# A change to a kernel

A Trainium2 kernel in raw Bass. Each change is traced through the code before it is run; then its result is given, and at the end why.

## The inputs

From the reference program:

~~~python
D_MODEL = 2048
BATCH = 1
SEQ = 256
DEPTH = 2
PLE_DIM = 256
POOL_EXPAND = 2
E_POOL = POOL_EXPAND * D_MODEL
POOL_WINDOWS = (2, 4, 8, 16)
N_POOL_GROUPS = len(POOL_WINDOWS)
G_POOL = E_POOL // N_POOL_GROUPS
N_HEADS = D_MODEL // 128
Q_RANK = 512
KV_RANK = 512
NOPE_DIM = 128
ROPE_DIM = 64
V_DIM = 128
QK_DIM = NOPE_DIM + ROPE_DIM
E_MLA = N_HEADS * V_DIM
ROPE_THETA = 10000.0
Q_BLOCK = 128
SM_SCALE = QK_DIM ** -0.5
NEG_INF = -1e30
EPS = 1e-6
N_POOL_LAYERS = (DEPTH + 1) // 2
N_MLA_LAYERS = DEPTH // 2
MLA_IN_DIM = Q_RANK + KV_RANK + ROPE_DIM + E_MLA
DEPTH_2 = 1
MEM_LEN = 256
HEAD_DIM = 64
A_WIDTH = 3 * D_MODEL // 8
A_HEADS = A_WIDTH // HEAD_DIM
A_PATTERNS = ((128, 1), (512, 4), (2048, 16))
B_WIDTH = D_MODEL // 4
B_HEADS = B_WIDTH // HEAD_DIM
BLOCK_Q = 128
C_HEADS = 4
C_VW = 3 * D_MODEL // 8
C_DV = C_VW // C_HEADS
C_DK = C_DV // 2
C_KW = C_HEADS * C_DK
C_GATE_RANK = 16
C_GATE_TAU = 16.0
C_CHUNK = 64
MIX_WIDTH = A_WIDTH + B_WIDTH + C_VW
def setup_inputs(seed=0):
    out = dict(first_inputs(seed))
    for name, value in second_inputs(seed + 1).items():
        if name != "x":
            out[name + "_2"] = value
    return out
def setup_inputs(seed=0):
    import zlib
    import numpy as np
    out = dict(_drawn_inputs(seed))
    spreads = {}
    factors = {'pool_scale': 2.949,
     'mla_q_norm': 4.87,
     'mla_kv_norm': 3.716,
     'ple_norm': 8.0,
     'mem_norm_2': 8.0,
     'f_bias_2': 64.0,
     'c_gate_b_2': 7.554,
     'c_norm_2': 5.779,
     'norm_cross_2': 8.0,
     'conv_b_2': 38.233,
     'norm_ffn_2': 8.0}
    for name, (base, spread) in spreads.items():
        noise = np.random.default_rng([zlib.crc32(name.encode()), seed]).standard_normal(out[name].shape)
        drawn = base * np.exp(spread * noise) if base else spread * noise
        out[name] = __import__('jax').numpy.asarray(drawn.astype(out[name].dtype))
    for name, factor in factors.items():
        out[name] = (out[name] * factor).astype(out[name].dtype)
    return out
~~~

## The kernel

This version passes the check below. Parts that the changes do not touch are left out, as marked.

~~~python
import math
from contextlib import ExitStack, contextmanager
import numpy as np
import concourse.bass as bass
from concourse import mybir
F32, F32R, I32 = mybir.dt.float32, mybir.dt.float32r, mybir.dt.int32
ACT = mybir.ActivationFunctionType
ALU = mybir.AluOpType
AXX = mybir.AxisListType.X
D = 2048
T = 256
KT = D // 128
NCH = D // 512
# ... lines 14 to 19 left out
A_W, B_W, C_KW, C_VW = 768, 512, 384, 768
A_H, B_H, C_H, C_DK, C_DV = 12, 8, 4, 96, 192
Z_W = 3 * A_W + 3 * B_W + B_H + 2 * C_KW + 2 * C_VW + 16
Z_QA, Z_KA, Z_VA = 0, A_W, 2 * A_W
Z_QB, Z_KB, Z_VB = 3 * A_W, 3 * A_W + B_W, 3 * A_W + 2 * B_W
Z_FL = 3 * A_W + 3 * B_W
# ... lines 26 to 32 left out
BUCKETS, MAX_DIST = 32, 2048
MASKED = -1e30
RAW, RING, LEAD = 8, 4, 3
LINEARS = [("pool", 160, 24), ("pool_out", 64, 4), ("proj0", 4, 4), ("gate0", 32, 4), ("mla_in", 49, 7), ("uq", 12, 6),
# ... lines 37 to 39 left out
CHUNKS_END = {n: sum(c for _, _, c in LINEARS[:k + 1]) for k, (n, _, _) in enumerate(LINEARS)}
TOTAL_UNITS = UNITS_END["down"]
GAIN_TILES = [
# ... lines 43 to 47 left out
GAIN = {name: 128 * t + sum(n for _, n in tile[:k]) for t, tile in enumerate(GAIN_TILES) for k, (name, _) in enumerate(tile)}
def shape_constants():
# ... lines 50 to 76 left out
    masks = [np.eye(128, dtype=bool)]
    for size in (128, 64, 32, 16, 8, 4, 2):
        mid = b // size * size + size // 2
        decay.append(((b >= mid) & (a >= mid) & (a <= b)) | ((b < mid) & (a > b) & (a < mid)))
        masks.append((a // size == b // size) & (b % size >= size // 2) & (a % size < size // 2))
    decay = np.stack(decay, 1).astype(np.float32).reshape(128, 9 * 128)
    masks = np.stack(masks, 1).astype(np.float32).reshape(128, 8 * 128)
# ... lines 84 to 90 stand in the diff
    def at(self, name, k=0):
        v = self.n.get(name, 0) + k
        return self.reg * self.per[name] + v if self.reg is not None and self.per.get(name) else v
    def add(self, name, k=1):
        self.n[name] = self.n.get(name, 0) + k
    @contextmanager
    def loop(self, reg, turns, **per):
        begin = dict(self.n)
        self.reg, self.per = reg, per
        yield
        got = {k: v - begin.get(k, 0) for k, v in self.n.items() if v != begin.get(k, 0)}
        assert got == {k: v for k, v in per.items() if v}, f"loop counts {got}, said {per}"
        for k, v in got.items():
            self.n[k] = begin.get(k, 0) + turns * v
        self.reg, self.per = None, {}
def units_of(nkt, width=512):
# ... lines 107 to 110 left out
def build(nc, a, out):
# ... lines 112 to 114 left out
    def S(name):
        if name not in sems:
            sems[name] = ctx.enter_context(nc.semaphore(name))
        return sems[name]
    base = (nc.sbuf_base + 63) // 64 * 64
    limit = nc.sbuf_usable_end
    def at(name, off, shape, dt=F32):
        size = int(np.prod(shape[1:])) * 4
        assert base + off + size <= limit, (name, base + off + size - limit)
        return nc.alloc_sbuf_tensor_at(name, shape, dt, offset=base + off)[:]
# ... lines 125 to 129 left out
    raw = fixed("raw", [128, RAW, 1024])
    w_hi = fixed("w_hi", [128, RING, 1024], F32R)
    w_lo = fixed("w_lo", [128, RING, 1024], F32R)
# ... lines 133 to 136 left out
    junk = fixed("junk", [128, 512])
# ... lines 138 to 140 left out
    rstd = fixed("rstd", [128, 16, 2])
# ... lines 142 to 144 left out
    def arena(name, off, shape, dt=F32):
        return at(name, A0 + off, shape, dt)
    xh = arena("x_hi", 0, [128, KT, T], F32R)
    xl = arena("x_lo", 16384, [128, KT, T], F32R)
# ... lines 149 to 190 left out
    LG_ = [arena(f"logits{j}", 7680 * j + 5632, [128, 512]) for j in range(4)]
    assert 7680 * 4 <= 32768
    nmx = arena("neg_max", 30720, [128, 4, 2])
    psm = arena("prob_sum", 30752, [128, 4, 2])
    prc = arena("prob_scale", 30784, [128, 4, 2])
# ... lines 196 to 232 stand in the diff
    fgs = arena("ffn_gate", 109568, [128, 2, 512])
    fvs = arena("ffn_val", 113664, [128, 2, 512])
    fcv = arena("ffn_conv", 117760, [128, 4, T])
    fyl = arena("ffn_y_lo", 32768, [128, FKT, T], F32R)
# ... lines 237 to 239 left out
    ps = ctx.enter_context(nc.psum_tensor("ps", [128, 8, 512], F32))[:]
    def MM(s, tt):
        return ps[:, 2 * s + tt, :]
    def TB(b):
        return ps[:, 4 + b, :]
# ... lines 245 to 255 left out
    w_in2, w_out2 = weights(a["w_in_2"][0]), weights(a["w_out_2"][0])
# ... lines 257 to 260 left out
    WB = len(WINDOWS)
    def products(eng, linear, more=0):
        eng.wait_ge(S("w_used"), UNITS_END[linear] + RING + more)
    def evacuated(eng, linear):
# ... lines 265 to 270 stand in the diff
    def banks_read(eng, t):
        for b in range(4):
            eng.wait_ge(S(f"t_free{b}"), (t.n["bank"] - b + 3) // 4 + 1)
    def gated(eng, n, chunks=4):
        eng.wait_ge(S("gated"), 2 + 4 * n + chunks)
    AT = {"mla": 0, "a": 16, "b": 28, "cross": 36, "end": 40}
    def heads_done(eng, before):
        eng.wait_ge(S("at_done"), AT[before] + 4)
# ... lines 279 to 283 left out
    def load_gains(eng, tiles, sem):
        for n in tiles:
            at_row = 0
            for name, r in GAIN_TILES[n]:
                eng.dma_start(rows[at_row:at_row + r, n, :], vectors[name].rearrange("(r c) -> r c", c=128)).then_inc(S(sem), 16)
                at_row += r
    def over_heads(eng, t, heads, step, behind=0, **per_turn):
# ... lines 291 to 304 left out
    def _(sp):
        t = Tally()
        def unit(src, kts, width):
# ... lines 308 to 312 left out
            dst = raw[:, slot, 0:n].rearrange("p (k n) -> p k n", n=width)
            sp.dma_start(dst, src).then_inc(S(f"raw_full{slot}"), 16)
            t.add("unit")
        def chunk(w, nkt, col, width=512):
            for kts in units_of(nkt, width):
                unit(w[:, kts[0]:kts[-1] + 1, bass.ds(col, width)], kts, width)
        def load(dst, src, sem):
            sp.dma_start(dst, src).then_inc(S(sem), 16)
        for tt in range(2):
            load(h[:, tt, :], a["x"][0, tt * 128:(tt + 1) * 128, :], "h_in")
        load(band.rearrange("p w n -> p (w n)"), a["c_band"], "band_in")
        with sp.Fori(0, WB) as g, t.loop(g, WB, unit=UNITS_POOL):
# ... lines 325 to 331 left out
        with sp.Fori(0, 2) as g, t.loop(g, 2, unit=32):
            for c in range(2):
                chunk(w_pout, 32, g * 1024 + c * 512)
        def columns(w, col=0):
            with sp.Fori(0, 2) as g, t.loop(g, 2, unit=16):
                for c in range(2):
                    chunk(w, KT, g * 1024 + (c * 512 + col))
# ... lines 339 to 349 left out
        with sp.Fori(0, 2) as g, t.loop(g, 2, unit=8):
            for c in range(4):
                chunk(w_ukv, 4, g * 2048 + c * 512)
        columns(w_mout)
# ... lines 354 to 364 stand in the diff
        with sp.Fori(0, 10) as g, t.loop(g, 10, unit=16):
            chunk(w_up, KT, g * 512 + D_FF)
            chunk(w_up, KT, g * 512)
        chunk(w_up, KT, 5120 + D_FF, 384)
# ... lines 369 to 372 left out
        for c in range(2):
            sp.wait_ge(S("final"), c + 1)
            load(out[0, c * 128:(c + 1) * 128, :], fout[:, c, :], "out_done")
        sp.wait_ge(S("out_done"), 32)
    @block.tensor
    def _(pe):
        t = Tally()
        pe.sem_inc(S("w_used"), RING)
        def take_bank():
            b = t.n.get("bank", 0) % 4
            pe.wait_ge(S(f"t_free{b}"), t.at(f"bank{b}", 1))
            t.add("bank")
            t.add(f"bank{b}")
            return b
        def to_bank(src, f0, tiles=2):
# ... lines 388 to 393 left out
        def xpose(src, nkt, ready=None):
# ... lines 395 to 405 left out
        def chunk(xhi, xlo, nkt, width=512, ready=None):
# ... lines 407 to 409 left out
            for kts in units:
                slot = t.n.get("unit", 0) % RING
                pe.wait_ge(S("w_lo"), t.at("unit", RAW + 1))
                for n, k in enumerate(kts):
# ... lines 414 to 417 left out
                    for tt in range(2):
                        tok = slice(tt * 128, tt * 128 + 128)
                        dst = MM(s, tt)[:, 0:width]
# ... lines 421 to 428 left out
        def first_chunk(src, source_ready=None):
            first = t.n["bank"]
            def turn(g):
                if source_ready:
                    source_ready(g)
                to_bank(src, g * 256)
            def ready(k):
                if k % 2 == 0:
                    if k // 2 + 3 < KT // 2:
                        turn(k // 2 + 3)
                    n = first + k // 2
                    pe.wait_ge(S(f"t_free{n % 4}"), n // 4 + 2)
            for g in range(3):
                turn(g)
            chunk(xh, xl, KT, ready=ready)
        def linear(src, source_ready=None):
            first_chunk(src, source_ready)
            for _ in range(3):
                chunk(xh, xl, KT)
        def columns(xhi=xh, xlo=xl, nkt=KT, turns=2, ready=None):
            with pe.Fori(0, turns) as g, t.loop(g, turns, unit=2 * len(units_of(nkt)), chunk=2, set0=1, set1=1):
                for c in range(2):
                    chunk(xhi, xlo, nkt, ready=ready if c == 0 else None)
# ... lines 452 to 466 left out
        with pe.Fori(0, WB) as g, t.loop(g, WB, unit=UNITS_POOL, chunk=6, set0=3, set1=3, bank=8, bank0=2, bank1=2,
                                         bank2=2, bank3=2):
# ... lines 469 to 497 left out
        columns(yh, yl, 32, ready=lambda k: pe.wait_ge(S("y_lo"), k // 8 + 1) if k % 8 == 0 else None)
# ... lines 499 to 509 left out
        for tt in range(2):
# ... lines 511 to 518 left out
        with pe.Fori(0, 2) as g, t.loop(g, 2, unit=8, chunk=4, set0=2, set1=2):
            for c in range(4):
                chunk(klh, kll, 4, ready=ready_kv if c == 0 else None)
        def attention(heads, d, dv, v_src, keys0=128, pe_part=False, forget=False):
            def step(j, head):
# ... lines 524 to 552 left out
                if head(1) is not None:
                    s = slot(j, 1)
                    pe.wait_ge(S("at_TE"), t.at("at", j))
                    for q, (c0, nk) in enumerate(((0, keys0), (keys0, 256))):
                        dst, tok = ps[:, s, c0:c0 + nk], slice(q * 128, q * 128 + 128)
# ... lines 558 to 571 left out
        ready_ple = last_banks(1)
        linear(gm)
        layer_end(1, ready_ple)
# ... lines 575 to 606 stand in the diff
            for m, c0 in enumerate((Z_QC, Z_KC)):
                for tt in range(2):
                    last = pe.transpose(TB(b)[0:C_DK, m * 256 + tt * 128:m * 256 + tt * 128 + 128],
                                        z[:, tt, c0 + hd * C_DK:c0 + hd * C_DK + C_DK], ident)
            last.then_inc(S("t_full"), 1)
        def decay_sums(lv):
            s = lv % 2
            if lv >= 2:
                pe.wait_ge(S("gla_e"), lv - 1)
# ... lines 616 to 620 left out
        pe.wait_ge(S("gla_in"), 48)
        decay_sums(0)
        banks_read(pe, t)
        for tt in range(2):
# ... lines 625 to 628 left out
            last.then_inc(S("t_full"), 1)
        for lv in range(8):
            if lv < 7:
                decay_sums(lv + 1)
            pe.wait_ge(S("gla_s"), lv + 1)
            for tt in range(2 if lv else 1):
                b = take_bank()
# ... lines 636 to 642 stand in the diff
        for hd in range(C_H):
            v0, v1 = (z[:, tt, Z_VC + hd * C_DV:Z_VC + (hd + 1) * C_DV] for tt in range(2))
            pe.matmul(ps[:, hd, 0:C_DV], gat[:, 0, hd, :], v0, start=True, stop=True)
# ... lines 646 to 653 stand in the diff
        xpose(cot, 4)
        ready = last_banks(2)
        for c in range(NCH):
            chunk(xh, xl, 4, ready=ready if c == 0 else None)
        first_chunk(h, lambda g: chunk_out(pe, "co", g // 2))
        def to_features(src, width, s, v):
            pe.wait_ge(S(f"mm_free{s}"), v)
# ... lines 661 to 671 left out
        with pe.Fori(0, 9) as g, t.loop(g, 9, unit=16, chunk=2, set0=1, set1=1, bank=4, bank0=1, bank1=1, bank2=1, bank3=1):
# ... lines 673 to 682 left out
    def _(act):
        t = Tally()
        def hi(k):
            for _ in range(k):
                u = t.n.get("unit", 0)
                if t.reg is not None or u < TOTAL_UNITS:
                    slot = u % RAW
                    full = 16 * (u // RAW + 1)
                    act.wait_ge(S(f"raw_full{slot}"), t.reg * (t.per["unit"] * 16 // RAW) + full if t.reg is not None else full)
                    act.wait_ge(S("w_used"), t.at("unit", 1))
                    act.activation(w_hi[:, u % RING, :], raw[:, slot, :], ACT.Copy).then_inc(S("w_hi"), 1)
                t.add("unit")
        def chunk(units):
            hi(units)
            s = t.n.get("chunk", 0) % 2
            t.add("chunk")
            act.wait_ge(S("w_used"), t.at("unit", RING - LEAD))
            return s
        def skip(units):
            hi(units)
            t.add("chunk")
        def xpose_hi(dst, nkt, g0=None):
            for g in range(nkt // 2):
                act.wait_ge(S("t_full"), t.at("bank", 1))
# ... lines 707 to 709 left out
                else:
                    for k in range(2):
                        last = act.activation(dst[:, 2 * g + k, :], bank[:, k * 256:k * 256 + 256], ACT.Copy,
# ... lines 713 to 722 stand in the diff
                for c in range(NCH):
                    square(src[:, tt, c * 512:(c + 1) * 512], sums[:, slot, tt, c:c + 1])
            act.wait_ge(S("junk_written"), t.at("junk"))
            act.sem_inc(S(f"sums{slot}"), 1)
        def first_chunk(g0=None, src=None, slot=None):
            for g in range(KT // 2):
                xpose_hi(xh[:, 2 * g:2 * g + 2, :], 2, None if g0 is None else g0 + 2 * g)
                hi(1)
                if src is not None:
                    c, tt = g // 2, g % 2
                    square(src[:, tt, c * 512:(c + 1) * 512], sums[:, slot, tt, c:c + 1])
            if src is not None:
                act.wait_ge(S("junk_written"), t.at("junk"))
                act.sem_inc(S(f"sums{slot}"), 1)
                root(slot)
            s = t.n["chunk"] % 2
            t.add("chunk")
            act.wait_ge(S("w_used"), t.at("unit", RING - LEAD))
            if src is not None:
                act.wait_ge(S(f"rstd{slot}"), 1)
            return s
# ... lines 744 to 746 left out
        def read_out(s, dst, func=ACT.Copy, scale=None, width=512):
            for tt in range(2):
                last = act.activation(dst(tt), MM(s, tt)[:, 0:width], func, scale=1.0 if scale is None else rstd[:, scale, tt:tt + 1])
            last.then_inc(S(f"mm_free{s}"), 1)
# ... lines 751 to 772 left out
        with act.Fori(0, WB) as g, t.loop(g, WB, unit=UNITS_POOL, chunk=6, bank=8):
# ... lines 774 to 781 left out
            for c in range(2):
                for k2 in range(2):
                    b = t.n["bank"] % 4
                    act.wait_ge(S("t_full"), t.at("bank", 1))
                    for k in range(2):
                        f = c * 4 + 2 * k2 + k
                        last = act.activation(y32[:, bass.ds(g * 8 + f, 1), :].rearrange("p o n -> p (o n)"),
                                              TB(b)[:, k * 256:k * 256 + 256], ACT.Copy,
                                              scale=gain[:, bass.ds(g * 8 + (GAIN["pool_scale"] + f), 1)])
# ... lines 791 to 818 left out
        with act.Fori(0, 2) as g, t.loop(g, 2, unit=16, chunk=2):
# ... lines 820 to 833 left out
        with act.Fori(0, 2) as g, t.loop(g, 2, unit=8, chunk=4):
            for c in range(4):
                read_out(chunk(2), lambda tt: kv[:, tt, bass.ds(g * 2048 + c * 512, 512)], scale=5)
        def attention(heads, d, keys0=128, pe_part=False):
            def step(j, head):
# ... lines 839 to 843 left out
                if head(0) is not None:
# ... lines 845 to 848 left out
                    act.activation(QK[s][0:d], TB(s)[0:d, :].rearrange("p (m n) -> p m n", m=2), ACT.Copy).then_inc(S("at_TE"), 1)
                if head(2) is not None:
                    s = slot(j, 2)
                    act.wait_ge(S("at_L"), t.at("at", j - 1))
                    for q, (c0, n) in enumerate(((0, keys0), (keys0, 256))):
                        last = act.activation(LG_[s][:, c0:c0 + n], LG_[s][:, c0:c0 + n], ACT.Exp, bias=nmx[:, s, q:q + 1],
                                              accum_out=psm[:, s, q:q + 1])
# ... lines 856 to 859 left out
        xpose_hi(ph, 2)
        for c in range(NCH):
            mixer_chunk(chunk(8) if c else first_chunk(), 6, c)
# ... lines 863 to 911 stand in the diff
            act.wait_ge(S("t_full"), t.at("bank", 1))
            b = t.n["bank"] % 4
            act.activation(gq[:, hd, :], TB(b)[0:C_DK, 0:256], ACT.Copy, scale=C_DK ** -0.5)
            act.activation(gk[:, hd, :], TB(b)[0:C_DK, 256:512], ACT.Copy).then_inc(S(f"t_free{b}"), 1)
# ... lines 916 to 933 stand in the diff
        products(act, "out2")
        read_out(first_chunk(GAIN["cross"], h, 10), lambda tt: cqt[:, tt, :], scale=10)
        attention(4, 128, keys0=256)
# ... lines 937 to 942 left out
        def silu_conv(width):
            act.wait_ge(S("conv_done"), t.at("conv", 1))
            act.activation(fcv[:, 0:width // 128, :], fcv[:, 0:width // 128, :], ACT.Silu).then_inc(S("conv_silu"), 1)
# ... lines 946 to 952 left out
        with act.Fori(0, 9) as g, t.loop(g, 9, unit=16, chunk=2, conv=1, bank=4):
            up_turn(512, 512)
        up_turn(512, 384)
        for n in range(4):
            act.wait_ge(S("y_pairs"), 2 * n + 2)
            act.activation(fyh[:, 8 * n:8 * n + 8, :], fy[:, 8 * n:8 * n + 8, :], ACT.Copy).then_inc(S("fy_hi"), 1)
# ... lines 959 to 971 left out
    def _(dve):
        t = Tally()
        dve.sem_inc(S("w_lo"), RAW)
        for name in ("mm_free0", "mm_free1", "t_free0", "t_free1", "t_free2", "t_free3"):
            dve.sem_inc(S(name), 1)
        dve.sem_inc(S("gated"), 2)
        dve.sem_inc(S("at_done"), 4)
        dve.sem_inc(S("at_PTE"), 4)
        def link(ins):
            ins.then_inc(S("dve_chain"), 1)
            t.add("chain")
            dve.wait_ge(S("dve_chain"), t.at("chain"))
        def lo(k):
            for _ in range(k):
                u = t.n.get("unit", 0)
                if t.reg is not None or u < TOTAL_UNITS:
                    dve.wait_ge(S("w_hi"), t.at("unit", 1))
                    dve.tensor_tensor(w_lo[:, u % RING, :], raw[:, u % RAW, :], w_hi[:, u % RING, :].bitcast(F32), ALU.subtract)\
                       .then_inc(S("w_lo"), 1)
                t.add("unit")
        def chunk(units):
            lo(units)
            s = t.n.get("chunk", 0) % 2
            t.add("chunk")
            dve.wait_ge(S("w_used"), t.at("unit", RING - LEAD))
            return s
        def skip(units):
            lo(units)
            t.add("chunk")
        def xpose_lo(dst, hi_part, nkt, g0=None):
# ... lines 1002 to 1016 left out
        def first_chunk(g0=None, slot=None, between=None):
            for g in range(KT // 2):
                k = slice(2 * g, 2 * g + 2)
                xpose_lo(xl[:, k, :], xh[:, k, :], 2, None if g0 is None else g0 + 2 * g)
                lo(1)
                if between:
                    between(g)
            if slot is not None:
                norm(slot)
            s = t.n["chunk"] % 2
            t.add("chunk")
            return s
        def mean(slot, width, cols=NCH):
# ... lines 1030 to 1035 left out
        def norm(slot, width=D):
# ... lines 1037 to 1043 left out
        for tt in range(2):
# ... lines 1045 to 1061 left out
        with dve.Fori(0, WB) as g, t.loop(g, WB, unit=UNITS_POOL, chunk=6, bank=8, xh=4):
# ... lines 1063 to 1079 left out
        def columns(turns=2, units=8):
            with dve.Fori(0, turns) as g, t.loop(g, turns, unit=2 * units, chunk=2):
                for c in range(2):
                    skip(units)
# ... lines 1084 to 1119 left out
        columns(units=16)
# ... lines 1121 to 1138 left out
        last = rope(kpe[:, :, 0:32], kpe[:, :, 32:64], rc_cos, rc_sin, [x[:, :, 0, :] for x in (ra, rb, rc_, rd)])
# ... lines 1140 to 1145 left out
        with dve.Fori(0, 2) as g, t.loop(g, 2, unit=8, chunk=4):
# ... lines 1147 to 1150 left out
        for tt in range(2):
# ... lines 1152 to 1157 left out
        def attention(heads, dv, scale, mask, put, keys0=128):
            def step(j, head):
# ... lines 1160 to 1166 left out
                if head(1) is not None:
                    s = slot(j, 1)
                    dve.wait_ge(S("at_S"), t.at("at", j))
                    for q, (c0, nk) in enumerate(((0, keys0), (keys0, 256))):
                        src, dst = ps[:, s, c0:c0 + nk], LG_[s][:, c0:c0 + nk]
# ... lines 1172 to 1178 left out
                    last.then_inc(S("at_L"), 1)
# ... lines 1180 to 1187 left out
        xpose_lo(pl, ph, 2)
        first_chunk()
        for c in range(1, NCH):
            skip(8)
# ... lines 1192 to 1222 stand in the diff
        t.add("bank", C_H)
        dve.wait_ge(S("gla_in"), 48)
        def attn_part(tt, lv, first=False):
            dve.wait_ge(S("t_full"), t.at("bank", 1))
            b = t.n["bank"] % 4
            src = TB(b).rearrange("p (h n) -> p h n", h=C_H)
            if first:
                ins = dve.tensor_tensor(gat[:, tt], src, gmask[:, 0, :].unsqueeze(1).broadcast_to([128, C_H, 128]), ALU.mult)
            elif lv == 0:
                ins = dve.tensor_copy(gat[:, 2], src)
            else:
                ins = dve.copy_predicated(gat[:, tt], gmask[:, lv, :].bitcast(I32).unsqueeze(1).broadcast_to([128, C_H, 128]), src)
            ins.then_inc(S(f"t_free{b}"), 1)
            t.add("bank")
# ... lines 1237 to 1270 stand in the diff
            add_chunk(chunk(8), c * 512)
        first_chunk(GAIN["cross"], 10)
        attention(4, 128, 128 ** -0.5, None, into(cot, 128, 0), keys0=256)
        xpose_lo(xl, xh, 4)
# ... lines 1275 to 1277 left out
        def up_turn(width, tile, then, units=8):
# ... lines 1279 to 1282 left out
            last.then_inc(S(f"mm_free{s}"), 1)
# ... lines 1284 to 1287 left out
            dve.wait_ge(S("t_full"), t.at("bank", 2))
# ... lines 1289 to 1309 left out
            for k2 in range(2):
                n = min(2, nt - 2 * k2)
                b = t.n["bank"] % 4
                ins = dve.tensor_tensor(fy[:, bass.ds(tile + 2 * k2, n), :], fcv[:, 2 * k2:2 * k2 + n, :],
# ... lines 1314 to 1319 left out
        with dve.Fori(0, 9) as g, t.loop(g, 9, unit=16, chunk=2, chain=3, bank=4, conv=1, pair=1):
# ... lines 1321 to 1336 left out
        for tt in range(2):
# ... lines 1338 to 1340 left out
    def _(pool):
        t = Tally()
        def stage(heads, d, q_src, k_src, q_cols=None, rows_src=None):
            def step(j, head):
                s = slot(j, 0)
                if head(4) is None:
                    if j == 0:
                        pool.wait_ge(S("at_done"), t.at("at", 4))
                elif rows_src is not None:
                    pool.wait_ge(S("at_S"), t.at("at", j - 3))
                else:
                    pool.wait_ge(S("at_T"), t.at("at", j - 3))
                pool.tensor_copy(SQ[s][:, :, 0:q_cols or d], q_src(head(0)))
                if rows_src is not None:
                    pool.tensor_copy(QP[s][0:2, :], rows_src(head(0)))
                pool.tensor_copy(SK[s][:, :, 0:d], k_src(head(0))).then_inc(S("at_stage"), 1)
            over_heads(pool, t, heads, step)
        def load(dst, src, sem):
            pool.dma_start(dst, src).then_inc(S(sem), 16)
# ... lines 1360 to 1367 left out
        layer_end(0)
        pool.wait_ge(S("mla_ready"), 2)
        load(ptok, tokens(a["p"][1, 0]), "ple_in1")
# ... lines 1371 to 1401 stand in the diff
        load(fgain, a["norm_final_2"].unsqueeze(0).broadcast_to([128, D]), "final_gain_in")
    ctx.close()
_INS = ["x", "p", "positions", "pre_norm", "post_norm", "pool_w_in", "pool_w_group", "pool_scale", "pool_w_out", "mla_w_in",
# ... lines 1405 to 1421 left out
~~~

## The check

Each version is built for the chip and then run in the instruction-level simulator with its race detector on. The run must end, and the outputs must be finite and agree with the reference within bounds. A version can fail by a data race, a semaphore race, a deadlock, NaN or inf, wrong values, a read of memory that it has not written, or a refusal by the build. The simulator fills memory that was never written with NaN and refuses most reads of bytes that still belong to an earlier tile.

## Change 1, to the kernel above

~~~diff
--- before.py
+++ after.py
@@ -84,7 +84,8 @@
     trio = np.concatenate([(a <= b), np.ones((128, 128), bool)], 1).astype(np.float32)
     freq = (10000.0 ** (-np.arange(0, ROPE, 2, dtype=np.float32) / np.float32(ROPE))).astype(np.float32)
     return {"ident": ident, "flip": np.ascontiguousarray(ident[::-1]), "band": band.reshape(128, 4 * 384), "causal": causal, "rel": rel, "decay": decay,
-            "masks": masks, "trio": trio, "freq": freq[None, :]}
+            "masks": masks, "trio": trio, "freq": freq[None, :],
+            "ones": np.ones((1, B_H * T), np.float32)}
 class Tally:
     def __init__(self):
         self.n, self.reg, self.per = {}, None, {}
@@ -196,37 +197,38 @@
     KVM = 115456 - 512
     memt = arena("mem_tokens", 32768, [128, 2, D])
     kvm = arena("mem_kv", KVM, [128, 2, 1024])
-    z = arena("z", 32768, [128, 2, Z_W])
-    relb = arena("rel_bias", 82112, [128, A_H, T])
-    mix = arena("mixed", 94400, [128, 2, D])
+    relb = arena("rel_bias", 32768, [128, A_H, T])
+    Z0 = 32768 + A_H * T * 4
+    z = arena("z", Z0, [128, 2, Z_W])
+    MIX0 = Z0 + 2 * Z_W * 4
+    mix = arena("mixed", MIX0, [128, 2, D])
     lgd = arena("log_decay", 110784, [128, 2, 392])
-    reltab = arena("rel_table", 0, [33, A_H])
-    relone = arena("rel_onehot", 64, [33, 384])
-    relrow = arena("rel_rows", 1600, [A_H, 384])
-    lx = arena("gate_logits", 4096, [128, 2, 392])
-    la = arena("gate_abs", 8192, [128, 2, 392])
-    lm = arena("gate_min", 12288, [128, 2, 392])
-    glt = arena("gl_T", 16384, [17, T])
-    w2a = arena("gate_w2", 18432, [17, C_KW])
-    fbias = arena("f_bias", 20480, [128, B_H])
-    flip = arena("flip", 24576, [128, 128])
-    trio = arena("running_sum", 20736, [128, 256])
-    lf8 = arena("log_forget", 21760, [128, 2, B_H])
+    la = arena("gate_abs", MIX0, [128, 2, 392])
+    lm = arena("gate_min", MIX0 + 3136, [128, 2, 392])
+    glt = arena("gl_T", MIX0 + 6272, [17, T])
+    w2a = arena("gate_w2", MIX0 + 7296, [17, C_KW])
+    trio = arena("running_sum", MIX0 + 8832, [128, 256])
+    relone = arena("rel_onehot", MIX0 + 9856, [33, 384])
+    relrow = arena("rel_rows", MIX0 + 11392, [A_H, 384])
+    flip = arena("flip", MIX0 + 12928, [128, 128])
+    reltab = arena("rel_table", MIX0 + 13440, [33, A_H])
+    fbias = arena("f_bias", MIX0 + 13504, [128, B_H])
+    lf8 = arena("log_forget", MIX0 + 13536, [128, 2, B_H])
     crow, ncrow = junk[0:B_H, 0:256], junk[0:B_H, 256:512]
     ck2 = arena("forget_k", 32768, [2, B_H, T])
-    cq2 = arena("forget_q", 32768 + 4 * Z_W, [2, B_H, T])
+    cq2 = arena("forget_q", 40960, [2, B_H, T])
+    dmat = arena("gla_sums", Z0 + 4096, [128, 9, 128])
+    gmask = arena("gla_masks", Z0 + 4 * Z_W, [128, 8, 128])
+    cnb = arena("c_norm", Z0 + 4 * Z_W + 4096, [128, C_DV])
+    assert 4096 + 9 * 512 <= 3 * A_W * 4 and 4096 + C_DV * 4 <= 3 * A_W * 4
     gq = arena("gla_q_T", 0, [96, C_H, T])
     gk = arena("gla_k_T", 4096, [96, C_H, T])
-    ge = arena("gla_decay", 8192, [96, C_H, T])
-    gqs = arena("gla_q_decayed", 12288, [96, C_H, T])
-    gks = arena("gla_k_decayed", 16384, [96, C_H, T])
+    ge = [arena(f"gla_decay{n}", o, [96, C_H, T]) for n, o in enumerate((8192, 26624))]
+    gqs = [arena(f"gla_q_decayed{n}", o, [96, C_H, T]) for n, o in enumerate((12288, 32768))]
+    gks = [arena(f"gla_k_decayed{n}", o, [96, C_H, T]) for n, o in enumerate((16384, 36864))]
     gat = arena("gla_attn", 20480, [128, 3, C_H, 128])
-    gmask = arena("gla_masks", 26624, [128, 8, 128])
-    dmat = arena("gla_sums", 32768, [128, 9, 128])
-    oc = arena("gla_out", 37376, [128, 2, C_H, C_DV])
-    cnb = arena("c_norm", 43520, [128, C_DV])
-    cst = arena("gla_stats", 44288, [128, 3, 8])
-    osq = arena("gla_squares", 32768 + 4 * Z_W, [128, 2, C_H, C_DV])
+    oc = arena("gla_out", 40960, [128, 2, C_H, C_DV])
+    cst = arena("gla_stats", 47104, [128, 3, 8])
     cqt = arena("cross_q", 32768, [128, 2, 512])
     cot = arena("cross_out", 36864, [128, 2, 512])
     fy = arena("ffn_y", 32768, [128, FKT, T])
@@ -265,6 +267,9 @@
         for back in (2, 1):
             c = CHUNKS_END[linear] - back
             eng.wait_ge(S(f"mm_free{c % 2}"), c // 2 + 2)
+    def gate_columns_out(eng):
+        n = CHUNKS_END["ckv"] + 2
+        eng.wait_ge(S(f"mm_free{n % 2}"), n // 2 + 2)
     def chunk_out(eng, linear, c):
         n = CHUNKS_END[linear] - 4 + c
         eng.wait_ge(S(f"mm_free{n % 2}"), n // 2 + 2)
@@ -354,11 +359,27 @@
         layer_end(1)
         for c in range(2):
             chunk(w_ckv, KT, c * 512)
-        with sp.Fori(0, 6) as g, t.loop(g, 6, unit=16):
+        for c in range(2):
+            chunk(w_in2, KT, c * 512)
+        gates = raw[:, t.n["unit"] % RAW, 0:KT * 48].rearrange("p (k n) -> p k n", n=48)
+        sp.wait_ge(S("w_lo"), t.at("unit", 1))
+        load(gates[:, :, 0:24], w_in2[:, 0:KT, Z_FL:Z_FL + 24], "forget_columns")
+        load(gates[:, :, 24:48], w_in2[:, 0:KT, 6144:Z_W], f"raw_full{t.n['unit'] % RAW}")
+        t.add("unit")
+        for c in range(2, 6):
+            chunk(w_in2, KT, c * 512)
+        with sp.Fori(0, 3) as g, t.loop(g, 3, unit=16):
             for c in range(2):
-                chunk(w_in2, KT, g * 1024 + c * 512)
-        chunk(w_in2, KT, 12 * 512, 24)
-        columns(w_out2)
+                chunk(w_in2, KT, g * 1024 + (c * 512 + 3072))
+        chunk(w_out2, KT, 0)
+        sp.wait_ge(S("at_L"), AT["b"])
+        sp.wait_ge(S("at_stage"), AT["b"])
+        load(ck2[0:1, :, :].rearrange("o h t -> o (h t)"), ncrow, "forget_in")
+        load(ck2[1:2, :, :].rearrange("o h t -> o (h t)"), a["c_ones"], "forget_in")
+        load(cq2[0:1, :, :].rearrange("o h t -> o (h t)"), a["c_ones"], "forget_in")
+        load(cq2[1:2, :, :].rearrange("o h t -> o (h t)"), crow, "forget_in")
+        for c in range(1, NCH):
+            chunk(w_out2, KT, c * 512)
         chunk(w_cq, KT, 0)
         for c in range(NCH):
             chunk(w_co, 4, c * 512)
@@ -575,32 +596,39 @@
         pe.wait_ge(S("mem_in"), 16)
         first_chunk(memt)
         chunk(xh, xl, KT)
+        pe.wait_ge(S("rel_tables"), 16 * 3)
+        pe.wait_ge(S("hyb_in"), 16 * 4)
+        b = take_bank()
+        pe.matmul(TB(b)[0:A_H, 0:384], reltab, relone, start=True, stop=True).then_inc(S("t_full"), 1)
         first_chunk(h, lambda g: gated(pe, 1, g // 2 + 1))
         chunk(xh, xl, KT)
-        columns(turns=5)
-        chunk(xh, xl, KT, 24)
-        evacuated(pe, "z")
-        pe.wait_ge(S("hyb_in"), 16 * 7)
-        b = take_bank()
-        pe.matmul(TB(b)[0:A_H, 0:384], reltab, relone, start=True, stop=True).then_inc(S("t_full"), 1)
+        for n in range(A_H // 2):
+            if n == 0:
+                pe.wait_ge(S("rel_in"), 16 * A_H)
+            b = take_bank()
+            pe.matmul(TB(b), flip, relb[:, 2 * n:2 * n + 2, :].rearrange("p h n -> p (h n)"), start=True, stop=True).then_inc(S("t_full"), 1)
+        chunk(xh, xl, KT, 48)
+        chunk(xh, xl, KT)
+        gate_columns_out(pe)
         b = take_bank()
         for tt in range(2):
             last = pe.transpose(TB(b)[0:16, tt * 128:tt * 128 + 128], z[:, tt, Z_GL:Z_GL + 16], ident)
         last.then_inc(S("t_full"), 1)
+        chunk(xh, xl, KT)
         banks_read(pe, t)
         for tt in range(2):
             b = take_bank()
             pe.matmul(TB(b)[:, 0:C_KW], glt[:, tt * 128:tt * 128 + 128], w2a, start=True, stop=True).then_inc(S("t_full"), 1)
+        chunk(xh, xl, KT)
         pe.wait_ge(S("log_forget"), 1)
         b = take_bank()
         pe.matmul(TB(b)[0:B_H, 0:256], lf8[:, 0, :], trio, start=True, stop=False)
         pe.matmul(TB(b)[0:B_H, 128:256], lf8[:, 1, :], trio[:, 0:128], start=False, stop=True).then_inc(S("t_full"), 1)
-        pe.wait_ge(S("rel_in"), 16 * A_H)
-        for n in range(A_H // 2):
-            b = take_bank()
-            pe.matmul(TB(b), flip, relb[:, 2 * n:2 * n + 2, :].rearrange("p h n -> p (h n)"), start=True, stop=True).then_inc(S("t_full"), 1)
+        chunk(xh, xl, KT)
+        columns(turns=3)
+        evacuated(pe, "z")
         attention(A_H, 64, 64, lambda kb, hd: z[:, kb, bass.ds(hd * 64 + Z_VA, 64)])
-        pe.wait_ge(S("forget_in"), 32)
+        pe.wait_ge(S("forget_in"), 64)
         attention(B_H, 64, 64, lambda kb, hd: z[:, kb, bass.ds(hd * 64 + Z_VB, 64)], forget=True)
         for hd in range(C_H):
             b = take_bank()
@@ -636,7 +664,7 @@
                 ktok = slice(tt * 128, tt * 128 + 128)
                 qtok = ktok if lv else slice(128, 256)
                 for hd in range(C_H):
-                    last = pe.matmul(TB(b)[:, hd * 128:hd * 128 + 128], gks[:, hd, ktok], gqs[:, hd, qtok], start=True, stop=True)
+                    last = pe.matmul(TB(b)[:, hd * 128:hd * 128 + 128], gks[lv % 2][:, hd, ktok], gqs[lv % 2][:, hd, qtok], start=True, stop=True)
                 last.then_inc(S("t_full"), 1)
         banks_read(pe, t)
         pe.wait_ge(S("gla_e"), 8)
@@ -646,8 +674,8 @@
             pe.matmul(ps[:, hd, C_DV:2 * C_DV], gat[:, 2, hd, :], v0, start=True, stop=False)
             last = pe.matmul(ps[:, hd, C_DV:2 * C_DV], gat[:, 1, hd, :], v1, start=False, stop=True)
         last.then_inc(S("gla_o"), 1)
-        pe.wait_ge(S("mix_ready"), 1)
-        linear(mix)
+        pe.wait_ge(S("gla_out_read"), 2)
+        linear(mix, lambda g: pe.wait_ge(S("mix_ready"), 1) if g == (A_W + B_W) // 256 else None)
         first_chunk(h, lambda g: chunk_out(pe, "out2", g // 2))
         evacuated(pe, "cq")
         attention(4, 128, 128, lambda kb, hd: kvm[:, kb, bass.ds(hd * 128 + 512, 128)], keys0=256)
@@ -713,10 +741,10 @@
                                               scale=gain[:, g0 + 2 * g + k:g0 + 2 * g + k + 1])
                 last.then_inc(S("x_hi"), 1)
                 t.add("bank")
-        def square(src, dst, scale=1.0):
+        def square(src, dst, scale=1.0, width=512):
             if t.n.get("junk"):
                 act.wait_ge(S("junk_written"), t.at("junk"))
-            act.activation(junk, src, ACT.Square, scale=scale, accum_out=dst).then_inc(S("junk_written"), 1)
+            act.activation(junk[:, 0:width], src, ACT.Square, scale=scale, accum_out=dst).then_inc(S("junk_written"), 1)
             t.add("junk")
         def squares(src, slot):
             for tt in range(2):
@@ -863,49 +891,50 @@
         layer_end(1, 6)
         for c in range(2):
             read_out(chunk(8) if c else first_chunk(GAIN["mem"], memt, 8), lambda tt: kvm[:, tt, c * 512:(c + 1) * 512], scale=8)
-        for c in range(2):
-            read_out(chunk(8) if c else first_chunk(GAIN["mix"], h, 9), lambda tt: z[:, tt, c * 512:(c + 1) * 512], scale=9)
-        with act.Fori(0, 5) as g, t.loop(g, 5, unit=16, chunk=2):
-            for c in range(2):
-                read_out(chunk(8), lambda tt: z[:, tt, bass.ds(g * 1024 + (c * 512 + 1024), 512)], scale=9)
-        read_out(chunk(1), lambda tt: z[:, tt, 6144:Z_W], scale=9, width=24)
-        act.wait_ge(S("t_full"), t.at("bank", 1))
-        b = t.n["bank"] % 4
-        act.activation(relrow, TB(b)[0:A_H, 0:384], ACT.Copy).then_inc(S(f"t_free{b}"), 1)
-        t.add("bank")
-        act.wait_ge(S("ones_set"), 2)
-        act.wait_ge(S("t_full"), t.at("bank", 1))
-        b = t.n["bank"] % 4
-        act.activation(glt[0:16, :], TB(b)[0:16, 0:256], ACT.Copy).then_inc(S(f"t_free{b}"), 1)
-        t.add("bank")
+        def from_bank(dst, src, *more):
+            b = t.n["bank"] % 4
+            act.wait_ge(S("t_full"), t.at("bank", 1))
+            last = act.activation(dst, TB(b)[src], ACT.Copy)
+            if more:
+                last = act.activation(more[0], TB(b)[src], ACT.Copy, scale=more[1])
+            last.then_inc(S(f"t_free{b}"), 1)
+            t.add("bank")
+        from_bank(relrow, (slice(0, A_H), slice(0, 384)))
         banks_read(act, t)
         act.dma_start(rel_scratch, relrow).then_inc(S("rel_out"), 16)
+        def z_out(s, c):
+            read_out(s, lambda tt: z[:, tt, c * 512:(c + 1) * 512], scale=9)
+        z_out(first_chunk(GAIN["mix"], h, 9), 0)
         act.wait_ge(S("rel_out"), 16)
         for hd in range(A_H):
             act.dma_start(relb[:, hd, :], bass.AP(tensor=rel_scratch.tensor, offset=hd * 384, ap=[[1, 128], [1, 256]]))\
                .then_inc(S("rel_in"), 16)
+        act.wait_ge(S("forget_columns"), 16)
+        z_out(chunk(8), 1)
+        for n in range(A_H // 2):
+            from_bank(relb[:, 2 * n:2 * n + 2, :].rearrange("p h n -> p (h n)"), (slice(0, 128), slice(0, 512)))
+        s = chunk(1)
+        for tt in range(2):
+            act.activation(la[:, tt, C_KW:C_KW + B_H], MM(s, tt)[:, 0:B_H], ACT.Copy, scale=rstd[:, 9, tt:tt + 1])
+            last = act.activation(z[:, tt, 6144:Z_W], MM(s, tt)[:, 24:48], ACT.Copy, scale=rstd[:, 9, tt:tt + 1])
+        last.then_inc(S(f"mm_free{s}"), 1)
+        z_out(chunk(8), 2)
+        act.wait_ge(S("ones_set"), 2)
+        from_bank(glt[0:16, :], (slice(0, 16), slice(0, 256)))
+        z_out(chunk(8), 3)
         t.add("bank", 2)
+        hi(3)
         act.wait_ge(S("gate_abs"), 1)
         act.activation(la, la, ACT.Exp, scale=-1.0).then_inc(S("gate_exp"), 1)
         act.wait_ge(S("gate_exp"), 1)
         act.activation(la, la, ACT.Ln, bias=1.0).then_inc(S("gate_exp"), 1)
-        act.wait_ge(S("t_full"), t.at("bank", 1))
-        b = t.n["bank"] % 4
-        act.activation(crow, TB(b)[0:B_H, 0:256], ACT.Copy)
-        act.activation(ncrow, TB(b)[0:B_H, 0:256], ACT.Copy, scale=-1.0).then_inc(S(f"t_free{b}"), 1)
-        t.add("bank")
-        for n in range(A_H // 2):
-            act.wait_ge(S("t_full"), t.at("bank", 1))
-            b = t.n["bank"] % 4
-            act.activation(relb[:, 2 * n:2 * n + 2, :].rearrange("p h n -> p (h n)"), TB(b), ACT.Copy).then_inc(S(f"t_free{b}"), 1)
-            t.add("bank")
-        banks_read(act, t)
-        act.sem_inc(S("sums_read"), 1)
+        z_out(chunk(5), 4)
+        from_bank(crow, (slice(0, B_H), slice(0, 256)), ncrow, -1.0)
+        z_out(chunk(8), 5)
+        with act.Fori(0, 3) as g, t.loop(g, 3, unit=16, chunk=2):
+            for c in range(2):
+                read_out(chunk(8), lambda tt: z[:, tt, bass.ds(g * 1024 + (c * 512 + 3072), 512)], scale=9)
         attention(A_H, 64)
-        heads_done(act, "b")
-        act.wait_ge(S("forget_ones"), 2)
-        act.dma_start(ck2[0:1, :, :].rearrange("o h t -> o (h t)"), ncrow).then_inc(S("forget_in"), 16)
-        act.dma_start(cq2[1:2, :, :].rearrange("o h t -> o (h t)"), crow).then_inc(S("forget_in"), 16)
         attention(B_H, 64)
         heads_done(act, "cross")
         for hd in range(C_H):
@@ -916,18 +945,24 @@
             t.add("bank")
         for lv in range(8):
             act.wait_ge(S("gla_d"), lv + 1)
-            if lv:
-                act.wait_ge(S("gla_s"), lv)
+            if lv >= 2:
+                act.wait_ge(S("gla_s"), lv - 1)
             s = lv % 2
-            act.activation(ge, ps[0:C_DK, 2 * s:2 * s + 2, :].rearrange("p b (h n) -> p (b h) n", h=2), ACT.Exp, scale=1.0 / 16.0)\
+            act.activation(ge[s], ps[0:C_DK, 2 * s:2 * s + 2, :].rearrange("p b (h n) -> p (b h) n", h=2), ACT.Exp, scale=1.0 / 16.0)\
                .then_inc(S("gla_e"), 1)
         for tt in range(2):
             last = act.activation(mix[:, tt, A_W + B_W:D], z[:, tt, Z_RC:Z_RC + C_VW], ACT.Silu)
         last.then_inc(S("rc_silu"), 1)
+        t.add("bank", 2 + 1 + 2 * 7)
+        act.wait_ge(S("gla_o"), 1)
+        for tt in range(2):
+            for hd in range(C_H):
+                square(ps[:, hd, tt * C_DV:(tt + 1) * C_DV], cst[:, 0, tt * C_H + hd:tt * C_H + hd + 1], width=C_DV)
+        act.wait_ge(S("junk_written"), t.at("junk"))
+        act.sem_inc(S("gla_out_read"), 1)
+        act.sem_inc(S("gla_squares"), 1)
         act.wait_ge(S("gla_ms"), 1)
         act.activation(cst[:, 1, :], cst[:, 0, :], ACT.Sqrt).then_inc(S("gla_root"), 1)
-        t.add("bank", 2 + 1 + 2 * 7)
-        act.wait_ge(S("gla_o"), 1)
         first_chunk()
         for c in range(1, NCH):
             skip(8)
@@ -1192,31 +1227,34 @@
         layer_end(1, 6, "mla_out")
         first_chunk(GAIN["mem"], 8)
         skip(8)
+        t.add("bank")
         first_chunk(GAIN["mix"], 9)
         skip(8)
-        columns(5)
+        t.add("bank", A_H // 2)
         skip(1)
-        evacuated(dve, "z")
-        products(dve, "z")
-        dve.wait_ge(S("hyb_in"), 16 * 7)
-        t.add("bank", 2)
-        for tt in range(2):
-            dve.tensor_tensor(lx[:, tt, C_KW:C_KW + B_H], z[:, tt, Z_FL:Z_FL + B_H], fbias, ALU.add)
+        skip(8)
+        t.add("bank")
+        skip(8)
+        gate_columns_out(dve)
+        link(dve.tensor_tensor(la[:, :, C_KW:C_KW + B_H], la[:, :, C_KW:C_KW + B_H], fbias.unsqueeze(1).broadcast_to([128, 2, B_H]), ALU.add))
         for tt in range(2):
             dve.wait_ge(S("t_full"), t.at("bank", 1))
             b = t.n["bank"] % 4
-            dve.tensor_copy(lx[:, tt, 0:C_KW], TB(b)[:, 0:C_KW]).then_inc(S(f"t_free{b}"), 1)
+            dve.tensor_copy(la[:, tt, 0:C_KW], TB(b)[:, 0:C_KW]).then_inc(S(f"t_free{b}"), 1)
             t.add("bank")
-        t.add("bank")
-        for b in range(2):
-            n = t.n["bank"] - 3 + b
-            dve.wait_ge(S(f"t_free{n % 4}"), n // 4 + 2)
-        link(dve.tensor_scalar(lm, lx, 0.0, None, ALU.min))
-        dve.scalar_tensor_tensor(la, lx, 0.0, lm, ALU.max, ALU.subtract).then_inc(S("gate_abs"), 1)
+        banks_read(dve, t)
+        link(dve.tensor_scalar(lm, la, 0.0, None, ALU.min))
+        dve.scalar_tensor_tensor(la, la, 0.0, lm, ALU.max, ALU.subtract).then_inc(S("gate_abs"), 1)
+        lo(3)
         dve.wait_ge(S("gate_exp"), 2)
         link(dve.tensor_tensor(lgd, lm, la, ALU.subtract))
         dve.tensor_scalar(lf8, lgd[:, :, C_KW:C_KW + B_H], 8.0, None, ALU.mult).then_inc(S("log_forget"), 1)
-        t.add("bank", A_H // 2)
+        skip(5)
+        t.add("bank")
+        skip(8)
+        columns(3)
+        evacuated(dve, "z")
+        products(dve, "z")
         banks_read(dve, t)
         attention(A_H, 64, 0.125, lambda hd: relb[:, bass.ds(hd, 1), :].rearrange("p o n -> p (o n)"), into(mix, 64, 0))
         attention(B_H, 64, 0.125, lambda hd: causal, into(mix, 64, A_W))
@@ -1237,34 +1275,40 @@
         for tt in range(2):
             attn_part(tt, 0, True)
         banks_read(dve, t)
+        def decayed(lv):
+            dve.wait_ge(S("gla_e"), lv + 1)
+            dve.tensor_tensor(gqs[lv % 2], gq, ge[lv % 2], ALU.mult)
+            dve.tensor_tensor(gks[lv % 2], gk, ge[lv % 2], ALU.mult).then_inc(S("gla_s"), 1)
+        decayed(0)
         for lv in range(8):
-            dve.wait_ge(S("gla_e"), lv + 1)
-            dve.tensor_tensor(gqs, gq, ge, ALU.mult)
-            dve.tensor_tensor(gks, gk, ge, ALU.mult).then_inc(S("gla_s"), 1)
+            if lv < 7:
+                decayed(lv + 1)
+            banks_read(dve, t)
             for tt in range(2 if lv else 1):
                 attn_part(tt, lv)
-            banks_read(dve, t)
         dve.wait_ge(S("gla_o"), 1)
         for tt in range(2):
             last = dve.tensor_copy(oc[:, tt], ps[:, 0:4, tt * C_DV:(tt + 1) * C_DV])
         link(last)
-        link(dve.tensor_tensor(osq, oc, oc, ALU.mult))
-        link(dve.reduce_sum(cst[:, 0, :], osq.rearrange("p t h n -> p (t h) n"), AXX))
+        dve.sem_inc(S("gla_out_read"), 1)
+        dve.wait_ge(S("gla_squares"), 1)
         dve.tensor_scalar(cst[:, 0, :], cst[:, 0, :], 1.0 / C_DV, EPS, ALU.mult, ALU.add).then_inc(S("gla_ms"), 1)
         dve.wait_ge(S("gla_root"), 1)
         link(dve.reciprocal(cst[:, 2, :], cst[:, 1, :]))
-        oc8 = oc.rearrange("p t h n -> p (t h) n")
-        link(dve.tensor_tensor(oc8, oc8, cst[:, 2, :].unsqueeze(2).broadcast_to([128, 8, C_DV]), ALU.mult))
-        link(dve.tensor_tensor(oc8, oc8, cnb.unsqueeze(1).broadcast_to([128, 8, C_DV]), ALU.mult))
-        dve.wait_ge(S("rc_silu"), 1)
-        mc = mix[:, :, A_W + B_W:D]
-        dve.tensor_tensor(mc, mc, oc.rearrange("p t h n -> p t (h n)"), ALU.mult).then_inc(S("mix_ready"), 1)
+        def gla_norm(g):
+            oc8 = oc.rearrange("p t h n -> p (t h) n")
+            if g == 0:
+                link(dve.tensor_tensor(oc8, oc8, cst[:, 2, :].unsqueeze(2).broadcast_to([128, 8, C_DV]), ALU.mult))
+            if g == 1:
+                dve.wait_ge(S("rc_gate"), 1)
+                mc = mix[:, :, A_W + B_W:D]
+                dve.tensor_tensor(mc, mc, oc.rearrange("p t h n -> p t (h n)"), ALU.mult).then_inc(S("mix_ready"), 1)
         def add_chunk(s, col):
             for tt in range(2):
                 hc = h[:, tt, bass.ds(col, 512)]
                 last = dve.tensor_tensor(hc, hc, MM(s, tt), ALU.add)
             last.then_inc(S(f"mm_free{s}"), 1)
-        s = first_chunk()
+        s = first_chunk(between=gla_norm)
         dve.wait_ge(S("w_used"), t.at("unit", RING - LEAD))
         add_chunk(s, 0)
         for c in range(1, NCH):
@@ -1371,31 +1415,33 @@
         stage(HEADS, 128, lambda hd: qt[:, :, bass.ds(hd * 192, 192)], lambda hd: kv[:, :, bass.ds(hd * 256, 128)], q_cols=192)
         layer_end(1)
         load(memt, tokens(a["mem_2"][0]), "mem_in")
-        products(pool, "z")
+        gated(pool, 1)
         pool.memset(reltab, 1.0).then_inc(S("ones_set"), 1)
         pool.memset(glt, 1.0).then_inc(S("ones_set"), 1)
-        load(relone, a["c_rel"], "hyb_in")
+        load(relone, a["c_rel"], "rel_tables")
+        load(flip, a["c_flip"], "rel_tables")
+        pool.wait_ge(S("ones_set"), 2)
+        load(reltab[0:BUCKETS, :], a["rel_table_2"], "rel_tables")
         load(w2a[0:16, :], a["c_gate_w2_2"][0], "hyb_in")
         load(w2a[16:17, :], a["c_gate_b_2"], "hyb_in")
         load(fbias, a["f_bias_2"].broadcast_to([128, B_H]), "hyb_in")
         load(trio, a["c_trio"], "hyb_in")
-        load(flip, a["c_flip"], "hyb_in")
-        pool.wait_ge(S("ones_set"), 2)
-        load(reltab[0:BUCKETS, :], a["rel_table_2"], "hyb_in")
-        pool.wait_ge(S("log_forget"), 1)
-        pool.wait_ge(S("rel_out"), 16)
-        pool.wait_ge(S("sums_read"), 1)
+        products(pool, "z")
+        evacuated(pool, "z")
         stage(A_H, 64, lambda hd: z[:, :, bass.ds(hd * 64 + Z_QA, 64)], lambda hd: z[:, :, bass.ds(hd * 64 + Z_KA, 64)])
         heads_done(pool, "b")
-        pool.memset(ck2, 1.0).then_inc(S("forget_ones"), 1)
-        pool.memset(cq2, 1.0).then_inc(S("forget_ones"), 1)
-        pool.wait_ge(S("forget_in"), 32)
-        stage(B_H, 64, lambda hd: z[:, :, bass.ds(hd * 64 + Z_QB, 64)], lambda hd: z[:, :, bass.ds(hd * 64 + Z_KB, 64)],
-              rows_src=lambda hd: cq2[:, bass.ds(hd, 1), :].rearrange("p o n -> p (o n)"))
-        heads_done(pool, "cross")
         load(gmask.rearrange("p l n -> p (l n)"), a["c_masks"], "gla_in")
         load(dmat.rearrange("p l n -> p (l n)"), a["c_decay"], "gla_in")
         load(cnb, a["c_norm_2"].broadcast_to([128, C_DV]), "gla_in")
+        pool.wait_ge(S("forget_in"), 64)
+        stage(B_H, 64, lambda hd: z[:, :, bass.ds(hd * 64 + Z_QB, 64)], lambda hd: z[:, :, bass.ds(hd * 64 + Z_KB, 64)],
+              rows_src=lambda hd: cq2[:, bass.ds(hd, 1), :].rearrange("p o n -> p (o n)"))
+        pool.wait_ge(S("gla_in"), 48)
+        pool.wait_ge(S("rc_silu"), 1)
+        mc8 = mix[:, :, A_W + B_W:D].rearrange("p t (h n) -> p t h n", n=C_DV)
+        for tt in range(2):
+            last = pool.tensor_tensor(mc8[:, tt], mc8[:, tt], cnb.unsqueeze(1).broadcast_to([128, C_H, C_DV]), ALU.mult)
+        last.then_inc(S("rc_gate"), 1)
         evacuated(pool, "cq")
         stage(4, 128, lambda hd: cqt[:, :, bass.ds(hd * 128, 128)], lambda hd: kvm[:, :, bass.ds(hd * 128, 128)])
         products(pool, "up")
~~~

### Trace

1. Hunks in order.
- Constants: adds `ones`, read as `a["c_ones"]`.
- Arena: `relb` at 32768, `z` at `Z0`, `mix` at `MIX0`; gate scratch goes into mix; `dmat`, `gmask`, `cnb` go into z; `ge`, `gqs`, `gks` are doubled; `lx`, `osq` go.
- `gate_columns_out` is added.
- SP: z chunk order, a 48-wide gate unit with `forget_columns`, four `forget_in` loads.
- PE: table, gate and flip matmuls move between chunks; `gla_out_read` replaces the early `mix_ready` wait.
- ACT: `from_bank`, gate outputs, squares from PSUM.
- DVE: in-place gate maths, `decayed`, `gla_norm` inside `first_chunk`.
- Pool: earlier loads, `rel_tables`, `rc_gate`.

2. Layout. Z_W = 2304+1536+8+768+1536+16 = 6168, so z takes 49344 B. Z0 = 45056, MIX0 = 94400, and mix ends at 110784, exactly where `lgd` starts. `lgd` ends at 113920, below KVM = 114944. Scratch in mix: la 0–3136, lm to 6272, glt to 7296, w2a to 8832, trio to 9856, relone to 11392, relrow to 12928, flip to 13440, reltab to 13488, fbias 13504–13536, lf8 to 13600. None of these overlap.

3. `memt` spans 32768–49152, under relb and the head of z. ACT writes z only after its own squares of memt and after transposes signalled by `t_full`; the relb loads come after z chunk 0. The PE reads of memt are over by then. What layer 1 kept at 94400–108000 is left out; the pool memsets wait for `gated(pool, 1)`, that is, the full count 10.

4. Can the gate unit hang? Let U be the first z unit. Chunks 0 and 1 are U..U+15, the gate unit is U+16. SP's `wait_ge(S("w_lo"), t.at("unit", 1))` needs unit U+8 split. Three units of lead plus eight in `first_chunk` split through U+10, so it is met before ACT waits on `forget_columns`. ACT converts U+11..U+18 afterwards and waits for `raw_full` too, so both loads into the slot are covered. One unit holds 16·48 = 768 elements. The total remains 97 units and 13 chunks.

5. Chunk order by engine. PE: 0, 1, six flips, gate, 2, transpose, 3, two matmuls, 4, sums, 5, then 6–11. ACT consumes 1+8+1+1+8+8 units in the same order, then `hi(3)` and `chunk(5)`. DVE mirrors it with `lo(3)`, `skip(5)`. Bank tallies agree: 1 (rel), 8, 6, 1 (glt), 2, 1. `hi(3)` converts U+36..U+38 and needs U+34 used; PE chunk 4 starts at U+33 with U+33..U+35 already split, so it advances. PE then stops at U+39 until ACT finishes Exp and Ln; those need only `gate_abs`, whose two matmuls precede chunk 4. No cycle.

6. Gate data. `hyb_in` receives four loads (64), `rel_tables` three (48), both matched by PE. DVE reads fbias without its own wait; `gate_columns_out(dve)` follows an ACT read of a PE chunk issued after PE's `hyb_in` wait, which orders it. The bias addition is linked, the copies into la are covered by `banks_read(dve, t)`, and lm is linked before la is overwritten. The removed `lx` has no reader left.

7. Forget rows. ck2 is 32768–40960, cq2 40960–49152. These lie over relb and z tt=0 columns 0–1023 (Q_A and part of K_A). SP waits for `at_L` ≥ 28 and `at_stage` ≥ 28, where 16 MLA heads plus 12 A heads give 28, so relb and staged Q/K reads are over. V_A begins at byte 51200. Four loads make 64, awaited by PE and Pool. ACT wrote crow before the copies that feed those heads. SP has first loaded eight out2 units, and the oldest of those slots frees with the last z unit, so this point is reachable. How `a` gets `c_ones` is left out.

8. GLA loads. dmat is 49152–53760, gmask 69728–73824, cnb to 74592, all in dead A columns after `heads_done(pool, "b")`. oc 40960–47104 and cst 47104–47200 lie in Q_A/cq2, whose last readers precede the cross-head wait.

9. Double buffers. lv=0: `decayed(0)`, then `decayed(1)` uses index 1. At lv=1, `decayed(2)` overwrites index 0, whose matmuls DVE saw through `t_full` in `attn_part(…, 0)`. At lv=6, `decayed(7)` rewrites index 1 after level 5's banks. ACT rewrites ge[s] with `gla_s` ≥ lv-1, so level lv-2 has been read. PE sums for lv+1 need `gla_e` ≥ lv. ge[1] ends at 30720, gqs[1]/gks[1] at 40960. Successive gat writes are separated by `banks_read` before each level.

10. Are the new squares ordered with the copy? ACT reads `ps[:, hd, …]` and DVE copies `ps[:, 0:4, …]`, both released by `gla_o`; nothing orders the two. Both only read, so the values cannot change by memory order. The Trainium skill's PSUM page does say that a ScalarE read against a VectorE read of one bank and quadrant collides on silicon. The check is a simulator with a race detector, and the printed lines do not tell whether it flags read against read. This remains a real risk.

11. Afterwards PE waits for `gla_out_read` ≥ 2, one per reader, before reusing banks 0–3. cst goes to DVE through `gla_squares`, raised after the last `junk_written`. Junk holds crow, but those loads finished before B attention.

12. Can `gla_norm` hang? PE turns 0–4 need only A and B columns; 1280/256 = 5, so turn 5 waits for `mix_ready` at k=4. DVE raises it at g=1 after bank 1 and one unit whose ring slot needs out2 unit 0 used, which happens at k=0,1. `rc_gate` comes from Pool after `rc_silu`, raised before ACT's wait on `gla_o`. Pool operands are all SBUF. Multiplying the gate by cnb first gives the same product.

13. Weighing. Ring counts, reused bytes and handovers close. The riskiest new reuse is cq2 over z, closed by `sp.wait_ge(S("at_stage"), AT["b"])`. The one open point is the concurrent ACT and DVE reads of step 10, which would surface as a bank conflict if the simulator counted reads. The expectation is that two reads are accepted and the version passes.

Verdict before the run: it passes the check (chance of passing: 64 in 100).

### Result

The version failed with a data race.

~~~text
PsumBankConflict: PSUM bank conflict (core 0): Activation READ(ps) and the earlier DVE READ(ps) both use PSUM bank 0, partitions 0-31, and nothing orders them: the earlier instruction is DVE instruction #1089 and engine Activation is only synchronized with DVE instructions through #1087.
Prior Instruction I-16344 : DVE TensorCopy out=[dt.float32@gla_out_160_set+768:[[1536, 128], [1, 768]]] in=[dt.float32@ps_set+192:[[4096, 128], [512, 4], [1, 192]]]  update:S[dve_chain]++1
Current Instruction I-13531 : ACT Activation wait:S[junk_written]>=68 out=[dt.float32@junk_56_set:[[512, 128], [1, 192]], dt.float32@gla_stats_161_set:[[24, 128], [1, 1]]] in=[dt.float32@ps_set:[[4096, 128], [1, 192]], 0, 1, 0] func=ActivationFunctionType.Square  update:S[junk_written]++1
  Fil
~~~

## Trying a fix

Step 10 named this pair. DVE #1089, offset 192 in `ps`, is the `tt=1` copy; Activation's first `Square`, also on bank 0, knows DVE only through #1087. The cut message asks for an order, so the copies must await `gla_squares`, which already follows the last square.

~~~diff
--- before.py
+++ after.py
@@ -1288,9 +1288,9 @@
                 attn_part(tt, lv)
         dve.wait_ge(S("gla_o"), 1)
+        dve.wait_ge(S("gla_squares"), 1)
         for tt in range(2):
             last = dve.tensor_copy(oc[:, tt], ps[:, 0:4, tt * C_DV:(tt + 1) * C_DV])
         link(last)
         dve.sem_inc(S("gla_out_read"), 1)
-        dve.wait_ge(S("gla_squares"), 1)
         dve.tensor_scalar(cst[:, 0, :], cst[:, 0, :], 1.0 / C_DV, EPS, ALU.mult, ALU.add).then_inc(S("gla_ms"), 1)
         dve.wait_ge(S("gla_root"), 1)
~~~

ACT raises `gla_squares` only after its wait on the last `junk_written`, so all eight squares precede both copies. The squares need `gla_o` and earlier ACT work, nothing from these copies, so no cycle arises. The total of `gla_out_read` stays 2 and `cst` keeps its handover. The remaining risk is a later fault in `gla_norm`, `rc_gate` or the late `mix_ready` wait that the first stop hid; their order traces clean. Chance of passing: 85 in 100.

The patched version passed the check.

The run confirms that the race is gone and that nothing hidden behind it failed; the patched version was not run on a chip. The patch cures the fault. It gives up the overlap of ACT's squares with DVE's copies and keeps the squares reading `ps`. ACT could instead wait for DVE's `gla_out_read` before squaring.

## Why change 1 failed

Any two engines' accesses to one PSUM bank and quadrant need an order, reads included and disjoint columns too. The run showed that the checker counts read against read, and the Trainium skill's PSUM page gives the same rule. Before the change only DVE read these outputs, squaring `oc` in SBUF.

A chip would be harmed if the reads overlap, which the shared release by `gla_o` makes likely (not run): the page reports `PSUM_COLLISION`, status 1004 and mostly wrong data for this pairing.

The trace in hindsight. Step 10 found the right pair, then set it aside with "Both only read, so the values cannot change by memory order". That reasoning does not hold for PSUM: the page says colliding readers mostly get wrong data. The step cited the collision rule and called it a real risk, but left open whether the race detector flags read against read. Step 13 turned this into "two reads are accepted" with no line behind it.

The evidence for the missing order was printed: both engines wait on the same `gla_o`, and both address banks 0 to 3 on all partitions. The listed failure kinds name a data race but not a PSUM bank conflict, so that list alone did not settle whether two reads count.

Step 11's check of `gla_out_read` ≥ 2 was correct for PE's reuse of the banks, but it orders nothing between the two readers. The patched version keeps that threshold. Step 5's list of ACT units, 1+8+1+1+8+8, does not recount: before `hi(3)` ACT consumes 8+8+1+8+8 = 33 units, which is the count that its U+33 and U+36 rest on. Step 7 says that the oldest of the eight out2 slots frees with the last z unit. It is the slot of the eighth out2 unit that does; the first one's frees with the z unit seven before the last. Neither slip has a part in the failure.

To carry over. When a change lets a further engine read or write a PSUM bank, as by moving an operand from SBUF to PSUM, check that semaphores order its accesses against those of every other engine to the same bank and quadrant. Two reads count, even on disjoint columns, and a shared release from PE does not order the readers.
